# A change to a kernel

A Trainium2 kernel in raw Bass. Each change is traced through the code before it is run; then its result is given, and at the end why.

## The inputs

From the reference program:

~~~python
D_MODEL = 1024
BATCH = 1
SEQ = 256
DEPTH = 2
N_META = 16
EPS = 1e-6
SSD_D_INNER = 2 * D_MODEL
SSD_HEAD_DIM = 64
SSD_HEADS = SSD_D_INNER // SSD_HEAD_DIM
SSD_GROUPS = 8
SSD_HPG = SSD_HEADS // SSD_GROUPS
SSD_STATE = 128
SSD_CONV = 4
SSD_CHUNK = 128
SSD_CONV_DIM = SSD_D_INNER + 2 * SSD_GROUPS * SSD_STATE
SSD_IN_DIM = SSD_D_INNER + SSD_CONV_DIM + SSD_HEADS
MLA_HEADS = 16
MLA_NOPE = 64
MLA_ROPE = 32
MLA_V = 64
MLA_QK = MLA_NOPE + MLA_ROPE
MLA_Q_RANK = 384
MLA_KV_RANK = 256
MLA_IN_DIM = MLA_Q_RANK + MLA_KV_RANK + MLA_ROPE
ROPE_THETA = 10000.0
ATTN_BLOCK = 128
D_FF = 4 * D_MODEL
N_SSD_LAYERS = (DEPTH + 1) // 2
N_MLA_LAYERS = DEPTH // 2
N_MEM = 256
RMS_EPS = 1e-6
N_SUBNORMS = 6
ML_HEADS = 4
ML_QK_DIM = D_MODEL // 2 // ML_HEADS
ML_V_DIM = D_MODEL // ML_HEADS
ML_CHUNK = 64
ML_GATE_CAP = 15.0
ML_IN_WIDTH = 2 * ML_HEADS * ML_QK_DIM + 2 * D_MODEL + 2 * ML_HEADS
SB_HEADS = 16
SB_HEAD_DIM = D_MODEL // SB_HEADS
SB_BLOCK = 128
XA_HEADS = 4
def setup_inputs(seed=0):
    out = dict(first_inputs(seed))
    for name, value in second_inputs(seed + 1).items():
        if name != "x":
            out[name + "_2"] = value
    return out
def setup_inputs(seed=0):
    import zlib
    import numpy as np
    out = dict(_drawn_inputs(seed))
    spreads = {}
    factors = {'ssd_norm': 2.672,
     'mla_q_a_norm': 8.0,
     'mla_kv_a_norm': 8.0,
     'mla_q_norm': 8.0,
     'mla_k_norm': 8.0,
     'mem_norm_gain_2': 28.159,
     'ml_head_gain_2': 51.136,
     'norm_gains_2': 4.818}
    for name, (base, spread) in spreads.items():
        noise = np.random.default_rng([zlib.crc32(name.encode()), seed]).standard_normal(out[name].shape)
        drawn = base * np.exp(spread * noise) if base else spread * noise
        out[name] = __import__('jax').numpy.asarray(drawn.astype(out[name].dtype))
    for name, factor in factors.items():
        out[name] = (out[name] * factor).astype(out[name].dtype)
    return out
~~~

## The kernel

This version passes the check below. Parts that the changes do not touch are left out, as marked.

~~~python
from contextlib import ExitStack
import concourse.bass as bass
from concourse import mybir
ALU = mybir.AluOpType
ACT = mybir.ActivationFunctionType
AX = mybir.AxisListType
F32 = mybir.dt.float32
F32R = mybir.dt.float32r
T1 = 272
T2 = 256
NMETA = 16
TILES = [(0, 16), (16, 128), (144, 128)]
LATENT = (3, 4, 5, 0, 1, 2)
QUART = [(0, 6), (6, 6), (12, 5), (17, 5)]
LOGS = "natural_log_exp_and_others"
EXPS = "exp_and_others"
# ... lines 17 to 23 stand in the diff
               ("qan", 3), ("kvan", 2), ("qn", 1), ("kn", 1), ("kn1", 1), ("memn", 8), ("ng", 96), ("gatb", 1),
               ("hg", 8)]:
    COLS[_n] = (_at, _w)
    _at += _w
NCOL = _at
NFIRST = COLS["ntge"][0]
KC = {
    "dt": 8, "ssd": 8, "ssdo": 8, "up0": 8, "down0": 8, "up1": 8, "down1": 8,
    "mlain": 8, "wqb": 3, "wk": 2, "wv": 8, "mlao": 8,
    "gate": 8, "mlin": 8, "mlo": 8, "sbqkv": 8, "sbo": 8,
    "xq0": 8, "xkv0": 8, "xo0": 8, "xq1": 8, "xkv1": 8, "xo1": 8, "gu0": 8, "gu1": 8,
    "fd0_6": 6, "fd0_5": 5, "fd1_6": 6, "fd1_5": 5,
}
NRAW = 4
NWS = 4
LEAD = 3
LEAD_LO = 2
def make_plan():
    p = [("dt", 0, 0)]
    p += [("ssd", 0, m) for m in range(48)]
    p += [("ssdo", r, m) for r in range(2) for m in range(8)]
    def mlp(l):
        up = [[(f"up{l}", 0, 8 * q + j) for j in range(8)] for q in range(4)]
        down = [[(f"down{l}", q, m) for m in range(8)] for q in range(4)]
        return up[0] + up[1] + down[0] + up[2] + down[1] + up[3] + down[2] + down[3]
    p += mlp(0)
    p += [("mlain", 0, j) for j in LATENT]
    p += [("wk", 0, c) for c in range(8)] + [("wqb", 0, h) for h in range(2)] + [("wv", 0, k) for k in range(2)]
    p += [("wqb", 0, h) for h in range(2, 16)]
    p += [("mlao", 0, m) for m in range(8)]
    p += mlp(1)
    xkv = [[(f"xkv{l}", 0, m) for m in range(16)] for l in range(2)]
    def out(name, fill):
        return [(name, 0, m) for m in range(8)] + fill
    def ffn(l):
        up = [[(f"gu{l}", 0, 2 * (c0 + j) + e) for j in range(n) for e in range(2)] for c0, n in QUART]
        down = [[(f"fd{l}_{n}", q % 2, m) for m in range(8)] for q, (c0, n) in enumerate(QUART)]
        return up[0] + up[1] + down[0] + up[2] + down[1] + up[3] + down[2] + down[3]
    p += [("gate", 0, 0)] + [("mlin", 0, m) for m in range(24)]
    p += xkv[0][0:6] + out("mlo", xkv[0][6:14])
    p += [("xq0", 0, m) for m in range(8)] + xkv[0][14:16] + out("xo0", xkv[1][0:5])
    p += ffn(0) + xkv[1][5:10]
# ... lines 66 to 73 left out
NORMS = {"mix0": ("lnmix", 0, 0, T1), "mlp0": ("lnmlp", 0, 0, T1), "mla": ("lnmix", 1, 0, T1),
         "mlp1": ("lnmlp", 1, NMETA, T2), "ml": ("ng", 0, NMETA, T2), "xa0": ("ng", 2, NMETA, T2),
         "ffn0": ("ng", 4, NMETA, T2), "sb": ("ng", 6, NMETA, T2), "xa1": ("ng", 8, NMETA, T2),
# ... lines 77 to 91 left out
    def then_inc(self, sem, n):
        return self
class Queue:
    def __init__(self, eng):
        self.eng, self.seen, self.i, self.fed, self.tab, self.root = eng, {}, 0, 0, "", None
    def wait_ge(self, sem, n):
        if self.eng is None:
            return
        assert n >= 1, sem.name
        if self.seen.get(sem.name, 0) < n:
            self.seen[sem.name] = n
            self.eng.wait_ge(sem, n)
# ... lines 104 to 108 left out
    def matmul(self, o, l, r, start, stop, skip=False):
        return self.eng.matmul(o, l, r, start=start, stop=stop, skip_group_check=skip) if self.eng else Nothing()
    def transpose(self, o, i, ident):
        return self.eng.transpose(o, i, ident) if self.eng else Nothing()
    def activation(self, o, i, f, scale=1.0, bias=0.0, accum=None):
        if self.eng is None:
            return Nothing()
        if accum is None:
            return self.eng.activation(o, i, f, bias=bias, scale=scale)
        return self.eng.activation(o, i, f, bias=bias, scale=scale, accum_out=accum)
# ... lines 119 to 143 left out
    def mset(self, o, v):
        return self.eng.memset(o, v) if self.eng else Nothing()
    def dma(self, o, i):
        return self.eng.dma_start(o, i) if self.eng else Nothing()
def bc(ap, n):
    return ap.unsqueeze(1).broadcast_to([ap.shape[0], n, ap.shape[1]])
def bl(ap, n):
    return ap.unsqueeze(2).broadcast_to([ap.shape[0], ap.shape[1], n])
def build_program(nc, cpack, xin, memin, W, out):
    with ExitStack() as ctx:
        def sb(name, shape, dt=F32):
            return ctx.enter_context(nc.sbuf_tensor(name, shape, dt))
# ... lines 156 to 158 left out
        def sig(name):
            sigs.append(Sig(sem(name)))
            return sigs[-1]
        cp = sb("cp", [128, NCOL])
        def cc(name, i=0, w=None, p0=0, p1=128):
            a, full = COLS[name]
            return cp[p0:p1, a + i:a + i + (full - i if w is None else w)]
        X = sb("X", [128, 8, T1])
        HNH = sb("HNH", [128, 8, T1], F32R)
        HNL = sb("HNL", [128, 8, T1], F32R)
        ASH = sb("ASH", [128, 16, T1], F32R)
        ASL = sb("ASL", [128, 16, T1], F32R)
        RAW = sb("RAW", [128, NRAW, 1024])
        WH = sb("WH", [128, NWS, 1024], F32R)
        WL = sb("WL", [128, NWS, 1024], F32R)
        SCR = sb("SCR", [128, 16128])
        Rbuf = sb("Rbuf", [128, 6, T1])
        SQ = sb("SQ", [128, 8, T1])
        TMP = sb("TMP", [128, 8, T1])
        MX2 = sb("MX2", [128, 16])
        RM = sb("RM", [128, T2])
# ... lines 180 to 184 left out
        at = [0]
# ... lines 186 to 210 left out
        def act_split(q, i):
            while q.fed < min(i + LEAD + 1, len(PLAN)):
# ... lines 213 to 218 left out
                q.activation(WH[:, j % NWS, 0:n], RAW[:, j % NRAW, 0:n], ACT.Copy).then_inc(*hi(j))
# ... lines 220 to 342 left out
            q.stt(w, w, -0.5 / D, r, ALU.mult, ALU.mult).then_inc(*nw(key, 1))
            q.wait_ge(*nw[key, 1])
            q.stt(r, w, 1.5, r, ALU.add, ALU.mult).then_inc(*rms(key))
        def act_norm(q, key, c, ready, free, d=None):
            gname, gi, t0, T = NORMS[key]
            x = X[:, c, t0:t0 + T]
            q.wait_ge(*ready)
            if free:
                q.wait_ge(*free)
            q.activation(HNH[:, c, 0:T] if d is None else d, x, ACT.Copy, cc(gname, gi * 8 + c, 1)).then_inc(*high(key, c))
            act_square(q, key, c, x, T, ready)
        def dve_norm(q, key, c, h=None, d=None):
            gname, gi, t0, T = NORMS[key]
            if h is None:
                h, d = HNH[:, c, 0:T], HNL[:, c, 0:T]
            q.wait_ge(*high[key, c])
            q.stt(d, X[:, c, t0:t0 + T], cc(gname, gi * 8 + c, 1), h.bitcast(F32), ALU.mult, ALU.subtract).then_inc(*hn(key, c))
        def act_part(q, tag, c, dst, src, free, *ready, scale=1.0):
            for w in ready:
                q.wait_ge(*w)
            if free:
                q.wait_ge(*free)
            q.activation(dst, src, ACT.Copy, scale).then_inc(*ah(tag, c))
        def dve_part(q, tag, c, dst, src, h):
            q.wait_ge(*ah[tag, c])
            q.tt(dst, src, h.bitcast(F32), ALU.subtract).then_inc(*al(tag, c))
        U = carve(2, T1)
        G6 = carve(3, 6, T1)
        YB = carve(2, 2, T1)
        dtT = carve(6, T1)
        dtk = carve(3, 32)
        adk = carve(3, 32)
        acs = carve(3, 32)
        dte = carve(2, 32)
        dec = carve(32)
        aex = carve(1)
        cbm = carve(2, 128)
        xdt = carve(2, 256)
        xdd = carve(2, 256)
        btk = carve(2, 128)
        EE = carve(2, 512)
# ... lines 384 to 391 stand in the diff
        dtd, dta = sig("dt_dve"), sig("dt_act")
        dtp = sig("dt_pe")
        ident, tap, tanh, silu = sig("conv_base"), sig("conv_tap"), sig("tanh"), sig("silu")
        prep_b, prep_a = sig("prep_b"), sig("prep_a")
        cbd, xdtd, xddd, btkd = sig("cb_masked"), sig("xdt"), sig("xdd"), sig("bt")
        cex, cem = sig("c_decay"), sig("c_scaled")
        rel, dexp, weighed = sig("decay_relu"), sig("decay_exp"), sig("weighed")
        yps, sps = sig("y_ps"), sig("state_ps")
        sta0, stv, sta1 = sig("state0"), sig("state1_decayed"), sig("state1")
        ytake, gated, vrow = sig("y_taken"), sig("y_gated"), sig("y_normed")
        def ssd_channel(n):
            g, j = divmod(n, 6)
            return 2 * g + j if j < 2 else (16 + g if j == 2 else 24 + g)
        FIRST = 6
        def ssd_source(n):
            return U[:, n % 2, :] if n < FIRST else bank_of(1 + n)[:, 0:T1]
        def ssd_ready(n):
            return evd[1 + n] if n < FIRST else use[1 + n]
        def ssd_read(n):
            return tap[n, 2] if n % 6 < 4 else silu[n]
        def ssd_cores(n):
            c = [(g, n - 6 * g - 5) for g in range(8) if 1 <= n - 6 * g - 5 <= 13]
            return c[::-1] if n < 48 else c
        def ssd_tile(g, i):
            o, L = TILES[i]
            return o, L, (3 * g + i) % 2
        def before(g, i, n):
            p = 3 * g + i - n
            return divmod(p, 3) if p >= 0 else None
        def pe_dt_core(q, k):
            b = banks[3]
            if k == 0:
                q.wait_ge(*dtd["adt"])
                for i, (o, L) in enumerate(TILES):
                    q.transpose(b[0:L, 64 * i:64 * i + 32], dtT[0:32, 0, o:o + L], cc("ident", 0, 32, 0, 32))
                    t = q.transpose(b[0:L, 64 * i + 32:64 * i + 64], dtT[0:32, 5, o:o + L], cc("ident", 0, 32, 0, 32))
                t.then_inc(*dtp(0))
            else:
                q.wait_ge(*dta["tok"])
                for i, (o, L) in enumerate(TILES):
                    q.matmul(b[0:L, 64 * i:64 * i + 32], cc("tri", 0, L, 0, L), adk[0:L, i, :], True, True)
                    t = q.matmul(b[:, 64 * i + 32:64 * i + 64], cc("ones", 0, 128, 0, L), adk[0:L, i, :], True, True)
                t.then_inc(*dtp(1))
        def pe_prepare(q, g, i):
            o, L, z = ssd_tile(g, i)
            G = G6[:, g % 3]
            b, a = banks[3], banks[4]
            p = before(g, i, 1)
            if p is None:
                q.wait_ge(*dtd["to_end", 1])
                q.wait_ge(*dta["dec"])
            else:
                q.wait_ge(*(btkd[p] if p[1] < 2 else xdtd[p]))
            q.wait_ge(*silu[6 * g + 3])
            q.matmul(b[0:L, 0:L], G[:, 2, o:o + L], G[:, 3, o:o + L], True, True)
            q.transpose(b[0:L, 128:256], G[:, 0, o:o + L], cc("ident"))
            t = q.transpose(b[0:L, 256:384], G[:, 1, o:o + L], cc("ident"))
            if i < 2:
                t = q.transpose(b[0:L, 384:512], G[:, 2, o:o + L], cc("ident"))
# ... lines 451 to 461 stand in the diff
            E4 = EE[:, z, :].rearrange("p (h l) -> p h l", h=4)
            p = before(g, i, 1)
            if p is not None:
                q.wait_ge(*ytake[p])
            q.wait_ge(*weighed[g, i])
            q.wait_ge(*xdtd[g, i])
            if i:
                q.wait_ge(*(sta0[g] if i == 1 else sta1[g]))
                q.wait_ge(*cem[g, i])
            for h in range(4):
                o_ = yb[64 * (h % 2):64 * (h % 2) + 64, 128 * (h // 2):128 * (h // 2) + L]
                t = q.matmul(o_, xdt[0:L, z, 64 * h:64 * h + 64], E4[0:L, h, 0:L], True, i == 0)
                if i:
                    t = q.matmul(o_, STA[:, i - 1, 64 * h:64 * h + 64], CE[:, 128 * h:128 * h + 128], False, True)
            t.then_inc(*yps(g, i))
            if i < 2:
                if i:
                    q.wait_ge(*sta0[g])
                elif g:
                    q.wait_ge(*sta1[g - 1])
                q.wait_ge(*btkd[g, i])
                q.wait_ge(*xddd[g, i])
                q.matmul(sbk[:, 0:256], btk[:, i, :], xdd[:, i, :], True, True).then_inc(*sps(g, i))
        def pe_group_sums(q, key, s, T, free):
            q.wait_ge(*free)
            for c in range(2):
                q.wait_ge(*square[key, c])
                t = q.matmul(SUMS[:, 0:T], cc("ones"), SQ[:, 2 * s + c, 0:T], c == 0, c == 1)
            t.then_inc(*summed(key))
        def pe_ssd_core(q, g, k):
            if k == 1:
                pe_prepare(q, g, 0)
            elif k == 2:
                pe_prepare(q, g, 1)
            elif k == 3:
                pe_apply(q, g, 0)
            elif k == 5:
                pe_apply(q, g, 1)
                pe_prepare(q, g, 2)
            elif k == 7:
                pe_apply(q, g, 2)
            elif k == 11:
# ... lines 504 to 518 left out
                if n in (1, 3):
                    pe_dt_core(q, n // 2)
            ax = as_chunks("ssd", 0, 16, T1)
            for m in range(8):
                for g, k in ssd_cores(48 + m):
                    pe_ssd_core(q, g, k)
                pe_block(q, "ssdo", 0, m, T1, ax[0:8])
            begun = []
            for n in range(56, 61):
                for g, k in ssd_cores(n):
                    pe_ssd_core(q, g, k)
                if n < 59:
                    i = q.block("ssdo", 1, n - 56)
                    pe_bank_free(q, i)
                    q.wait_ge(*lo[i])
                    pe_chunks(q, i, T1, ax[8:16], 0, 6)
                    begun.append(i)
            for m in range(8):
                if m < 3:
                    pe_chunks(q, begun[m], T1, ax[8:16], 6, 8)
                else:
                    pe_block(q, "ssdo", 1, m, T1, ax[8:16])
                pe_feed(q, "mlp0", m, T1, rms["ssd", 7])
        def act_dt(q):
            d = [dtT[0:32, k, :] for k in range(6)]
            q.activation(aex[0:32, :], cc("alog", 0, 1, 0, 32), ACT.Exp).then_inc(*dta("a"))
            q.wait_ge(*evd[0])
            q.activation(d[1], d[0], ACT.Abs, 1.0, cc("dtb", 0, 1, 0, 32)).then_inc(*dta("abs"))
            q.wait_ge(*dta["abs"])
            q.activation(d[1], d[1], ACT.Exp, -1.0).then_inc(*dta("exp"))
            q.wait_ge(*dta["exp"])
            q.activation(d[3], d[1], ACT.Identity, 1.0, cc("one", 0, 1, 0, 32)).then_inc(*dta("1+e"))
            q.activation(d[5], d[0], ACT.Relu, 1.0, cc("dtb", 0, 1, 0, 32)).then_inc(*dta("relu"))
            q.wait_ge(*dta["1+e"])
            q.activation(d[2], d[3], ACT.Ln).then_inc(*dta("ln"))
            q.wait_ge(*dta["ln"])
            q.activation(d[0], d[2], ACT.Exp, -1.0).then_inc(*dta("1/"))
        def act_dt_core(q, k):
            b = banks[3]
            q.wait_ge(*dtp[k])
            if k == 0:
                for i, (o, L) in enumerate(TILES):
# ... lines 561 to 567 stand in the diff
                for i, (o, L) in enumerate(TILES):
                    q.activation(acs[0:L, i, :], b[0:L, 64 * i:64 * i + 32], ACT.Copy).then_inc(*dta("acs", i))
                q.activation(dec[:, :], b[:, 96:128], ACT.Exp).then_inc(*dta("dec"))
                for i in range(2):
# ... lines 572 to 577 stand in the diff
            E4 = EE[:, z, :].rearrange("p (h l) -> p h l", h=4)
            A4 = a[:, :].rearrange("p (h l) -> p h l", h=4)
            if i < 2:
                q.wait_ge(*xdtd[g, i])
                if g:
                    q.wait_ge(*sps[g - 1, i])
                else:
                    q.wait_ge(*spare["btk"])
                q.activation(btk[0:L, i, :], b[0:L, 384:512], ACT.Copy).then_inc(*btkd(g, i))
            q.wait_ge(*prep_a[g, i])
            if i:
                p = (g, 1) if i == 2 else (g - 1, 2)
                if p[0] >= 0:
                    q.wait_ge(*yps[p])
                q.activation(CE[:, :], a[:, :], ACT.Exp).then_inc(*cex(g, i))
            p = before(g, i, 2)
            if p is not None:
                q.wait_ge(*yps[p])
            for h in range(4):
                t = q.activation(E4[0:L, h, 0:L], A4[0:L, h, 0:L], ACT.Relu, -1.0, acs[0:L, i, 4 * g + h:4 * g + h + 1])
            t.then_inc(*rel(g, i))
            q.wait_ge(*rel[g, i])
            q.activation(E4[0:L, :, 0:L], E4[0:L, :, 0:L], ACT.Exp, -1.0).then_inc(*dexp(g, i))
        def act_ssd_core(q, g, k):
            s = g % 2
            key = ("ssd", g)
            if k == 1:
                act_prepare(q, g, 0)
            elif k == 2:
                act_prepare(q, g, 1)
            elif k == 3:
                q.wait_ge(*sps[g, 0])
                if g:
                    q.wait_ge(*yps[g - 1, 1])
                    q.wait_ge(*stv[g - 1])
# ... lines 613 to 619 stand in the diff
            elif k == 11:
                act_table(q, key, row(RG0 + s, T1), T1, 256, vrow[g - 2, 1] if g > 1 else None)
            elif k == 13:
                for c in range(2):
                    act_part(q, "ssd", 2 * g + c, ASH[:, 2 * g + c, 0:T1], TMP[:, 6 + c, 0:T1],
                             use[AT["ssd", 0, FIRST - 1]], vrow[g, c], scale=cc("ssdn", 2 * g + c, 1))
        def act_ssd_item(q, n):
            if n >= 2:
                q.wait_ge(*silu[n - 2])
            q.table(EXPS)
            d = TMP[:, 3 + n % 2, 0:T1]
            if n % 6 < 4:
                q.wait_ge(*tap[n, 2])
                q.activation(d, TMP[:, n % 3, 0:T1], ACT.Tanh).then_inc(*tanh(n))
            else:
                q.wait_ge(*ssd_ready(n))
                q.activation(d, ssd_source(n), ACT.Tanh, 0.5).then_inc(*tanh(n))
        def act_normed(q, c):
            q.wait_ge(*xn[c])
            q.activation(HNH[:, c, 0:T1], SQ[:, c, 0:T1], ACT.Copy, cc("lnmix", c, 1)).then_inc(*nh(c))
        def act_ssd(q):
            q.table(LOGS)
            q.wait_ge(s_cp[0], 16)
            for c in range(8):
                act_norm(q, "mix0", c, (s_x[c // 2], 16), None, ASH[:, 8 + c, 0:T1])
            act_split(q, -LEAD)
            act_table(q, "mix0", row(RST, T1), T1, 1024)
            act_block(q, "dt", 0, 0, T1)
            act_dt(q)
            for n in range(48):
                act_block(q, "ssd", 0, n, T1)
                if n % 6 < 4:
                    ch = ssd_channel(n)
                    q.wait_ge(*halved["b"])
                    q.wait_ge(*ssd_ready(n))
                    if n >= 3:
                        q.wait_ge(*silu[n - 3])
                    q.activation(TMP[:, n % 3, 0:T1], ssd_source(n), ACT.Identity, cc("convw", 96 + ch, 1),
                                 cc("convb", ch, 1)).then_inc(*ident(n))
                if n < 4:
                    act_normed(q, 2 * n)
                    act_normed(q, 2 * n + 1)
# ... lines 662 to 697 left out
        def dve_dt_core(q, k):
            b = banks[3]
            if k == 0:
                q.wait_ge(*dtd["adt"])
                for i, (o, L) in enumerate(TILES):
                    q.scan(dtT[0:32, 3, o:o + L], cc("ones", 0, L, 0, 32), dtT[0:32, 5, o:o + L], 0.0, ALU.mult,
                           ALU.add).then_inc(*acd("scanned", i))
            else:
# ... lines 706 to 711 left out
                q.wait_ge(*aca["high"])
                q.tt(ACS[32:64, :], dtT[0:32, 3, :], ACS[0:32, :].bitcast(F32), ALU.subtract).then_inc(*acd("low"))
# ... lines 714 to 738 left out
            o, L, z = ssd_tile(g, i)
            E4 = EE[:, z, :].rearrange("p (h l) -> p h l", h=4)
            q.wait_ge(*dexp[g, i])
            q.wait_ge(*cbd[g, i])
            q.tt(E4[0:L, :, 0:L], E4[0:L, :, 0:L], bc(cbm[0:L, z, 0:L], 4), ALU.mult).then_inc(*weighed(g, i))
        def dve_take(q, g, i):
            o, L, z = ssd_tile(g, i)
            G, y = G6[:, g % 3], YB[:, g % 2]
            if i == 1:
                q.wait_ge(*sta0[g])
                q.wait_ge(*dta["dec"])
                if g:
                    q.wait_ge(*yps[g - 1, 2])
                q.tt(STA[:, 1, :].rearrange("p (h d) -> p h d", h=4), STA[:, 0, :].rearrange("p (h d) -> p h d", h=4),
                     bl(dec[:, 4 * g:4 * g + 4], 64), ALU.mult).then_inc(*stv(g))
                q.wait_ge(*stv[g])
                q.wait_ge(*sps[g, 1])
                q.tt(STA[:, 1, :], STA[:, 1, :], banks[6][:, 0:256], ALU.add).then_inc(*sta1(g))
            q.wait_ge(*yps[g, i])
            q.wait_ge(*silu[6 * g + 1])
            if g > 1:
                q.wait_ge(*vrow[g - 2, 1])
            for c in range(2):
                t = q.stt(y[:, c, o:o + L], G[:, c, o:o + L], cc("ssdd", 2 * g + c, 1),
                          banks[5][:, 128 * c:128 * c + L], ALU.mult, ALU.add)
            t.then_inc(*ytake(g, i))
        def dve_ssd_core(q, g, k):
            s = g % 2
            key = ("ssd", g)
            y = YB[:, s]
            if k == 1:
                dve_prepare(q, g, 0)
            elif k == 2:
                dve_weigh(q, g, 0)
                dve_prepare(q, g, 1)
            elif k == 3:
                dve_weigh(q, g, 1)
                dve_take(q, g, 0)
            elif k == 5:
                dve_prepare(q, g, 2)
                dve_take(q, g, 1)
            elif k == 6:
# ... lines 781 to 786 stand in the diff
            elif k == 12:
                dve_newton(q, key, row(RG0 + s, T1), SUMS[:, 0:T1], 256, rough[key])
            elif k == 13:
                q.wait_ge(*rms[key])
                if g:
                    q.wait_ge(*al["ssd", 2 * g - 1])
                for c in range(2):
                    q.tt(TMP[:, 6 + c, 0:T1], y[:, c, :], row(RG0 + s, T1), ALU.mult).then_inc(*vrow(g, c))
                for c in range(2):
                    q.wait_ge(*ah["ssd", 2 * g + c])
                    q.stt(ASL[:, 2 * g + c, 0:T1], TMP[:, 6 + c, 0:T1], cc("ssdn", 2 * g + c, 1),
                          ASH[:, 2 * g + c, 0:T1].bitcast(F32), ALU.mult, ALU.subtract).then_inc(*al("ssd", 2 * g + c))
        def dve_silu(q, n):
            q.wait_ge(*tanh[n])
            if n >= 18:
                q.wait_ge(*gated[n // 6 - 3])
            v = TMP[:, n % 3, 0:T1] if n % 6 < 4 else ssd_source(n)
            q.stt(G6[:, n // 6 % 3, n % 6, :], TMP[:, 3 + n % 2, 0:T1], 1.0, v, ALU.add, ALU.mult).then_inc(*silu(n))
        def dve_taps(q, n):
            if n % 6 < 4:
                q.wait_ge(*ident[n])
                for k in range(3):
                    if k:
                        q.wait_ge(*tap[n, k - 1])
                    v = TMP[:, n % 3, 3 - k:T1]
                    q.stt(v, ssd_source(n)[:, 0:T1 - 3 + k], cc("convw", 32 * k + ssd_channel(n), 1), v, ALU.mult,
                          ALU.add).then_inc(*tap(n, k))
        def dve_normed(q, c):
            q.wait_ge(*rms["mix0"])
            q.wait_ge(*summed["mix0"])
            q.tt(SQ[:, c, 0:T1], X[:, c, 0:T1], row(RST, T1), ALU.mult).then_inc(*xn(c))
        def dve_normed_low(q, c):
            q.wait_ge(*nh[c])
            q.stt(HNL[:, c, 0:T1], SQ[:, c, 0:T1], cc("lnmix", c, 1), HNH[:, c, 0:T1].bitcast(F32), ALU.mult,
                  ALU.subtract).then_inc(*nl(c))
        def dve_x(q, name, r, m, ready):
            i, b = dve_block(q, name, r, m, T1)
            q.wait_ge(*use[i])
            if ready:
                q.wait_ge(*ready)
            q.tt(X[:, m, 0:T1], X[:, m, 0:T1], b, ALU.add).then_inc(*evd(i))
        def dve_ssd(q):
            for c in range(8):
                dve_norm(q, "mix0", c, ASH[:, 8 + c, 0:T1], ASL[:, 8 + c, 0:T1])
            dve_split(q, -LEAD_LO)
            dve_newton(q, "mix0", row(RST, T1), SUMS[:, 0:T1], 1024, rough["mix0"])
            i, b = dve_block(q, "dt", 0, 0, T1)
            dve_split(q, 3 - LEAD_LO)
            dve_dt(q, b)
            for n in range(48):
                i, b = dve_block(q, "ssd", 0, n, T1)
                if n < FIRST:
                    q.wait_ge(*use[i])
                    if n >= 2:
                        q.wait_ge(*ssd_read(n - 2))
                    q.tt(U[:, n % 2, :], b, row(RST, T1), ALU.mult).then_inc(*evd(i))
                if n < 4:
                    dve_normed(q, 2 * n)
                    dve_normed(q, 2 * n + 1)
                if n >= 2:
                    dve_silu(q, n - 2)
                if n >= 1:
                    dve_taps(q, n - 1)
                if n < 4:
                    dve_normed_low(q, 2 * n)
                    dve_normed_low(q, 2 * n + 1)
                for g, k in ssd_cores(n):
                    dve_ssd_core(q, g, k)
                if n in (1, 3):
                    dve_dt_core(q, n // 2)
            dve_silu(q, 46)
            dve_silu(q, 47)
            for m in range(8):
                for g, k in ssd_cores(48 + m):
                    dve_ssd_core(q, g, k)
                dve_x(q, "ssdo", 0, m, (s_x[m // 2], 16))
            dve_split(q, AT["ssdo", 0, 7] + 1)
            for n in range(56, 61):
                for g, k in ssd_cores(n):
                    dve_ssd_core(q, g, k)
            for m in range(8):
                dve_x(q, "ssdo", 1, m, evd[AT["ssdo", 0, m]])
                if m:
                    dve_norm(q, "mlp0", m - 1)
        def pool_ssd(q):
# ... lines 872 to 877 stand in the diff
                for g, k in ssd_cores(n):
                    if k in (2, 5):
                        i = 1 if k == 2 else 2
                        o, L = TILES[i]
                        C4 = CE[:, :].rearrange("p (h l) -> p h l", h=4)
                        q.wait_ge(*cex[g, i])
                        q.tt(C4, C4, bc(G6[:, g % 3, 3, o:o + L], 4), ALU.mult).then_inc(*cem(g, i))
            for m in range(8):
                pool_pair(q, "mlp0", m, T1)
        r2 = sig("r_squared")
        sqr = sig("relu_squared")
        xadd = sig("x_added")
        MT = (T1, T2)
        def up_free(l, q4):
            if q4 > 1:
                return use[AT[f"down{l}", q4 - 2, 7]]
            return use[AT["ssdo", 1, 7]] if l == 0 else use[AT["mlao", 0, 7]]
        def mlp_order():
            return [("up", 0), ("up", 1), ("down", 0), ("up", 2), ("down", 1), ("up", 3), ("down", 2), ("down", 3)]
        def pe_mlp(q, l, nxt):
            key = f"mlp{l}"
            xs = hn_chunks(key)
            for kind, q4 in mlp_order():
                for m in range(8):
                    if kind == "up":
                        pe_block(q, f"up{l}", 0, 8 * q4 + m, MT[l], xs)
                        if q4 == 0 and m == 0:
                            pe_rest(q, key, MT[l])
                    else:
                        pe_block(q, f"down{l}", q4, m, MT[l], as_chunks(("up", l, q4), q4 % 2 * 8, 8, MT[l]))
                        if q4 == 3:
                            pe_feed(q, nxt, m, NORMS[nxt][3], rms[key])
        def act_mlp(q, l, nxt):
            key, T = f"mlp{l}", MT[l]
            for kind, q4 in mlp_order():
                if kind == "down" and q4 == 3:
                    q.table(LOGS)
                for m in range(8):
                    if kind == "up":
                        n, c = 8 * q4 + m, q4 % 2 * 8 + m
                        i, b = act_block(q, f"up{l}", 0, n, T)
# ... lines 919 to 977 left out
        at[0] = 0
# ... lines 979 to 991 left out
        RKP = sb("RKP", [128, T1], F32R)
        RSEL = sb("RSEL", [128, 16], F32R)
        LMH = sb("LMH", [128, 2, 32], F32R)
        LML = sb("LML", [128, 2, 32], F32R)
        SQM = sb("SQM", [128, 2, 128])
        IDR = sb("IDR", [128, 128], F32R)
        CMR = sb("CMR", [128, 128], F32R)
# ... lines 999 to 1107 left out
        def pe_key_root(q, h):
            if h:
                q.wait_ge(*kw[h - 1])
            else:
                q.wait_ge(*eva[AT["wk", 0, 7]])
                q.wait_ge(*rkd["low"])
            q.matmul(banks[2][:, 0:T1], RSEL[:, h:h + 1].broadcast_to([128, 128]), RKP[:, :], True, True).then_inc(*bk(h))
# ... lines 1115 to 1239 left out
        def act_lat(q, j):
            act_part(q, "lat", j, ASH[:, j, 0:T1], ql[:, j, :], use[AT["down0", 2, 7]], evd[AT["mlain", 0, j]],
                     scale=cc("qan", j, 1) if j < 3 else cc("kvan", j - 3, 1))
            if j > 2:
                m = ql[:, j, 0:16].unsqueeze(1).broadcast_to([128, 2, 16])
                act_part(q, "meta", j - 3, LMH[:, j - 3, :].rearrange("p (a b) -> p a b", b=16), m, None,
                         scale=cc("kvan", j - 3, 1))
                q.activation(SQM[:, j - 3, :].rearrange("p (a b) -> p a b", b=16),
                             ql[:, j, 0:16].unsqueeze(1).broadcast_to([128, 8, 16]), ACT.Square)
# ... lines 1249 to 1273 left out
        def act_transposed(q, p):
# ... lines 1275 to 1277 left out
            q.activation(PT1[:, p % 2, :], banks[5][:, :], ACT.Copy).then_inc(*pt1(p))
        def act_transposed_rest(q, p):
# ... lines 1280 to 1282 left out
            q.activation(PT2[:, p % 2, 0:256], banks[6][:, 0:256], ACT.Copy)
            q.wait_ge(*cleared["PT2"])
            q.activation(PT2[0:32, p % 2, 256:512], banks[6][0:32, 256:512], ACT.Copy).then_inc(*pt2(p))
# ... lines 1286 to 1293 left out
        def act_mla(q):
            q.table(LOGS)
            q.activation(IDR[:, :], cc("ident"), ACT.Copy).then_inc(*maskr("ident"))
            q.activation(CMR[:, :], cc("cmask"), ACT.Copy).then_inc(*maskr("mask"))
            q.activation(RSEL[:, :], cc("rsel"), ACT.Copy).then_inc(*maskr("selectors"))
# ... lines 1299 to 1310 left out
            for c in range(8):
# ... lines 1312 to 1315 left out
                q.activation(Kt[0:64, 2 * c + 1, :], b[64:128, :], ACT.Copy)
# ... lines 1317 to 1329 left out
            q.activation(RKP[0:16, :], RK[0:16, 1, :], ACT.Copy).then_inc(*rka("high"))
# ... lines 1331 to 1360 left out
        def dve_low_lat(q, j):
# ... lines 1362 to 1364 left out
            if j > 2:
                q.wait_ge(*ah["meta", j - 3])
                q.stt(LML[:, j - 3, :].rearrange("p (a b) -> p a b", b=16),
                      ql[:, j, 0:16].unsqueeze(1).broadcast_to([128, 2, 16]), cc("kvan", j - 3, 1),
# ... lines 1369 to 1449 left out
        def dve_mla(q):
# ... lines 1451 to 1497 left out
            q.tt(RKP[32:48, :], RK[0:16, 1, :], RKP[0:16, :].bitcast(F32), ALU.subtract).then_inc(*rkd("low"))
# ... lines 1499 to 1538 left out
        def pool_mla(q):
            q.mset(RKP[:, :].bitcast(F32), 0.0).then_inc(*rkz(0))
            q.mset(vmt, 0.0).then_inc(*cleared("vmt"))
            q.mset(PT2[:, :, 256:512], 0.0).then_inc(*cleared("PT2"))
# ... lines 1543 to 1558 left out
        at[0] = 0
# ... lines 1560 to 1568 left out
        NEXT = {"mlo": "xa0", "xo0": "ffn0", "fd0": "sb", "sbo": "xa1", "xo1": "ffn1", "fd1": None}
        GAIN = {"mlo": 1, "xo0": 3, "fd0": 5, "sbo": 7, "xo1": 9, "fd1": 11}
        HNFREE = {"xa0": ("mlin", 0, 23), "ffn0": ("xq0", 0, 7), "sb": ("gu0", 0, 43), "xa1": ("sbqkv", 0, 23),
                  "ffn1": ("xq1", 0, 7)}
        LAST = {"ml": ("down1", 3, 7), "xa0": ("mlin", 0, 23), "ffn0": ("xq0", 0, 7), "sb": ("fd0_5", 1, 7),
# ... lines 1574 to 1631 left out
        def act_fill_end(q, kind, l, m):
            if kind == "k":
# ... lines 1634 to 1637 left out
                q.activation(KM[:, m, :], bank_of(i)[:, 0:T2], ACT.Copy).then_inc(*eva(i))
# ... lines 1639 to 1643 left out
            for t in range(2):
                q.activation(VM[:, t, 256 * m:256 * m + 256], bank_of(i + t)[:, 0:256], ACT.Copy).then_inc(*eva(i + t))
# ... lines 1646 to 1771 left out
        at[0] = base
# ... lines 1773 to 1800 left out
        def pe_ml_core(q, h, k):
            s = h % 2
            E = E3[:, s, :]
            if k == 0:
                sel = cc("ident", h, 1).broadcast_to([128, 128])
# ... lines 1806 to 1903 left out
        def act_mlstm(q):
            act_block(q, "gate", 0, 0, T2)
            act_table(q, "ml", row(RST, T2), T2, 1024, r2[1])
            for n in range(24):
# ... lines 1908 to 1915 left out
                if j == 3:
# ... lines 1917 to 1921 left out
                    for t in range(2):
                        q.activation(vtk2[:, h % 2, t, :], bank_of(i - 1 + t)[:, 0:256], ACT.Copy,
# ... lines 1924 to 2044 left out
        def pool_mlstm(q):
# ... lines 2046 to 2056 left out
            q.mset(gt[:, 4:6, :], 0.0).then_inc(*gzero(0))
# ... lines 2058 to 2065 left out
        at[0] = base
# ... lines 2067 to 2138 left out
        def act_xa_core(q, l, h, k):
# ... lines 2140 to 2148 left out
            elif k == 1:
# ... lines 2150 to 2152 left out
                q.activation(PX[:, s].rearrange("p j q -> p (j q)"), banks[5][:, :], ACT.Copy).then_inc(*xp(l, h))
# ... lines 2154 to 2344 left out
        at[0] = base
# ... lines 2346 to 2356 left out
        def pe_sb_core(q, c, k):
# ... lines 2358 to 2381 left out
            else:
                if c:
                    q.wait_ge(*al["sb", c - 1])
# ... lines 2385 to 2392 left out
        def pe_sb(q):
            xs = hn_chunks("sb")
            for n in range(24):
                pe_block(q, "sbqkv", 0, n, T2, xs)
                if n == 0:
                    pe_rest(q, "sb", T2)
# ... lines 2399 to 2405 left out
            pe_post(q, "sbo", as_chunks("sb", 0, 8, T2), rms["sb"])
            pe_post_norm(q, "sbo")
        def act_sb_core(q, c, k):
# ... lines 2409 to 2425 left out
            else:
                act_part(q, "sb", c, ASH[:, c, 0:T2], banks[6][:, 0:T2], use[AT["fd0_5", 0, 7]], sbo[c, 1])
        def act_sb(q):
            q.table(LOGS)
            for n in range(24):
                act_block(q, "sbqkv", 0, n, T2)
                if n == 0:
                    act_table(q, "sb", row(RST, T2), T2, 1024, evd[AT[LAST["sb"]]])
# ... lines 2434 to 2444 left out
        def dve_sb_core(q, c, k):
# ... lines 2446 to 2461 left out
            else:
                dve_part(q, "sb", c, ASL[:, c, 0:T2], banks[6][:, 0:T2], ASH[:, c, 0:T2])
        def dve_sb(q):
            R = row(RST, T2)
            dve_norm(q, "sb", 7)
            for n in range(24):
# ... lines 2468 to 2470 left out
                if n == 0:
                    dve_newton(q, "sb", R, SUMS[:, 0:T2], 1024, rough["sb"])
                    q.wait_ge(*rms["sb"])
# ... lines 2474 to 2586 left out
def kernel(**inputs):
# ... lines 2588 to 2595 left out
    def padded(w, m, at=0):
        o = np.zeros((w.shape[0], m), np.float32)
# ... lines 2598 to 2607 left out
    arr["ssd"] = lay(np.concatenate(cols, 1), 1, 8)
# ... lines 2609 to 2614 left out
    arr["mlain"] = lay(np.concatenate([wm[:, 0:640], np.zeros((1024, 64), np.float32), kp, kp[:, 16:32],
                                       kp[:, 0:16]], 1), 1, 8)
    wq = f["mla_w_q_b"][0].reshape(384, 16, 96)
    arr["wqb"] = lay(np.concatenate([wq, wq[:, :, 80:96], wq[:, :, 64:80]], 2).reshape(384, 2048), 1, 3)
# ... lines 2619 to 2623 left out
    gw = np.zeros((1024, 128), np.float32)
# ... lines 2625 to 2631 left out
    arr["mlin"] = lay(np.concatenate(cols, 1), 1, 8)
# ... lines 2633 to 2639 left out
    for l in range(2):
# ... lines 2641 to 2643 left out
        arr[f"xkv{l}"] = np.concatenate([lay(kv[:, 0:1024], 1, 8), vv], 1)
# ... lines 2645 to 2650 left out
    C = np.zeros((128, NCOL), np.float32)
    def put(name, a, i=0, p0=0):
        c = COLS[name][0] + i
        C[p0:p0 + a.shape[0], c:c + a.shape[1]] = a
    def colm(v):
        return v.reshape(-1, 128).T
    j = np.arange(128)
    put("eps", np.full((128, 1), 1e-6, np.float32))
    put("one", np.ones((128, 1), np.float32))
    put("ident", np.eye(128, dtype=np.float32))
    le = (j[:, None] <= j[None, :]).astype(np.float32)
    lt = (j[:, None] < j[None, :]).astype(np.float32)
    put("tri", le)
    put("ntge", -(j[:, None] >= j[None, :]).astype(np.float32))
    put("nones", -np.ones((128, 128), np.float32))
    put("ones", np.ones((128, 128), np.float32))
    one = np.ones((128, 128), np.float32)
    put("m384", np.concatenate([le, one, le], 1))
    put("s384", np.concatenate([lt, one, lt], 1))
    neg = np.where(lt > 0, 0.0, -1e30).astype(np.float32)
    put("n384", np.concatenate([neg, 0 * one, neg], 1))
    put("cmask", np.where(j[None, :] <= j[:, None], 0.0, -1e30).astype(np.float32))
    sel = np.zeros((128, 142), np.float32)
    sel[0:64, 14] = 1.0
    sel[64:128, 15] = 1.0
    put("sel2", sel)
    bdm = np.zeros((128, 128), np.float32)
    bdm[0:16, 0:64] = 1.0
    bdm[16:32, 64:128] = 1.0
    put("bdm", bdm)
    rsel = np.zeros((128, 16), np.float32)
    rsel[0:16] = np.eye(16)
    rsel[32:48] = np.eye(16)
    put("rsel", rsel)
    put("i384", np.full((128, 1), 1.0 / 384, np.float32))
    put("i256", np.full((128, 1), 1.0 / 256, np.float32))
    inv = (1.0 / (np.float32(10000.0) ** (np.arange(0, 32, 2, dtype=np.float32) / np.float32(32)))).astype(np.float32)
    ang = (np.arange(T1, dtype=np.float32)[:, None] * inv[None, :]).astype(np.float32)
    put("cs", np.concatenate([np.ones((64, T1), np.float32), np.cos(ang).T, np.cos(ang).T, -np.sin(ang).T,
                              np.sin(ang).T], 0))
    put("onerow", np.ones((128, 256), np.float32))
    for l in range(2):
        put("lnmix", colm(f["ln_mix"][l]), 8 * l)
        put("lnmlp", colm(f["ln_mlp"][l]), 8 * l)
        for i in range(6):
            put("ng", colm(f["norm_gains_2"][l, i]), 8 * (6 * l + i))
    for k in range(4):
# ... lines 2698 to 2704 stand in the diff
    put("ssdd", np.broadcast_to(d[:, 1][None, :], (64, 16)), 0, 64)
    put("ssdn", colm(f["ssd_norm"][0]))
    put("qan", colm(f["mla_q_a_norm"][0]))
    put("kvan", colm(f["mla_kv_a_norm"][0]))
    swap = list(range(96)) + list(range(80, 96)) + list(range(64, 80))
    put("qn", f["mla_q_norm"][0][swap][:, None])
    put("kn", f["mla_k_norm"][0][swap][:, None])
    put("kn1", np.concatenate([f["mla_k_norm"][0][0:64], np.ones(64, np.float32)])[:, None])
    put("memn", colm(f["mem_norm_gain_2"]))
    put("gatb", f["ml_b_gate_2"][0][0:4, None])
    put("gatb", f["ml_b_gate_2"][0][4:8, None], 0, 32)
    put("hg", colm(f["ml_head_gain_2"][0]))
    def feat(a):
        return np.ascontiguousarray(a.T.reshape(8, 128, a.shape[0]).transpose(1, 0, 2))
    x_all = feat(np.concatenate([f["meta_tokens"], f["x"][0]], 0))
    mem = feat(f["mem_2"][0])
    nc = bacc.Bacc("TRN2", target_bir_lowering=False, num_devices=1, dynamic_dma_scratch_size=1024)
    arrays = {"in_cpack": C, "in_x": x_all, "in_mem": mem}
    for n, a in arr.items():
        arrays["in_w_" + n] = a
    ap = {n: nc.dram_tensor(n, list(a.shape), mybir.dt.float32, kind="ExternalInput").ap() for n, a in arrays.items()}
    out = nc.dram_tensor("out_0", [128, 8, T2], mybir.dt.float32, kind="ExternalOutput").ap()
    W = {n: ap["in_w_" + n] for n in arr}
    build_program(nc, ap["in_cpack"], ap["in_x"], ap["in_mem"], W, out)
    r = run_kernel(nc, [arrays], core_ids=[0])
    o = r.results[0]["out_0"]
    return np.ascontiguousarray(o.transpose(2, 1, 0).reshape(1, T2, 1024))
~~~

## The check

Each version is built for the chip and then run in the instruction-level simulator with its race detector on. The run must end, and the outputs must be finite and agree with the reference within bounds. A version can fail by a data race, a semaphore race, a deadlock, NaN or inf, wrong values, a read of memory that it has not written, or a refusal by the build. The simulator fills memory that was never written with NaN and refuses most reads of bytes that still belong to an earlier tile. The race detector takes semaphore waits and drains, with what follows from them, as order. Queue order serves between TensorE's matmuls and transposes, except in the row-tile case below; on another engine it does not order a compute instruction's write after an earlier compute instruction's read, whatever the distance. It also counts as data races, when nothing orders them, two engines on one PSUM bank and 32-partition quadrant, reads included; two matmuls from different row tiles of one tiling mode into one bank and quadrant; and two Pool instructions in which different Q7 cores both read or both write the same 16 partitions, the cores being counted from each operand's start partition. A wait on an engine's compute instruction covers its earlier compute instructions. Most reads of SBUF or PSUM bytes last written under another tensor's name are refused, padding included.

## Change 1, to the kernel above

~~~diff
--- before.py
+++ after.py
@@ -17,7 +17,7 @@
 COLS = {}
 _at = 0
 for _n, _w in [("eps", 1), ("one", 1), ("lnmix", 16), ("ones", 128), ("ident", 128), ("tri", 128), ("convw", 128),
-               ("convb", 32), ("dtb", 1), ("dsel", 32), ("alog", 1), ("ssdd", 16), ("ssdn", 16), ("lnmlp", 16),
+               ("convb", 32), ("dtb", 1), ("dsel", 12), ("alog", 1), ("ssdd", 16), ("ssdn", 16), ("lnmlp", 16),
                ("ntge", 128), ("nones", 128),
                ("m384", 384), ("s384", 384), ("n384", 384), ("cmask", 128), ("sel2", 142), ("bdm", 128),
                ("i384", 1), ("i256", 1), ("rsel", 16), ("cs", 272), ("onerow", 256),
@@ -384,8 +384,10 @@
         CE = carve(512)
         STA = carve(2, 256)
         ACS = sb("ACS", [64, T1], F32R)
-        DSEL = sb("DSEL", [64, 32], F32R)
+        DSEL = sb("DSEL", [128, 8], F32R)
+        HROW = sb("HROW", [128, 4, T1], F32R)
         halved = sig("conv_halved")
+        hclear = sig("head_rows_cleared")
         spare = sig("spare_state_rows")
         xn, nh, nl = sig("x_normed"), sig("xn_high"), sig("xn_low")
         acd, aca = sig("decay_rows_dve"), sig("decay_rows_act")
@@ -451,11 +453,10 @@
             t.then_inc(*prep_b(g, i))
             if p is not None:
                 q.wait_ge(*rel[p])
-            q.wait_ge(*acd["low"])
-            for h in range(4):
-                t = q.matmul(a[:, 128 * h:128 * h + L], DSEL[:, 4 * g + h:4 * g + h + 1].broadcast_to([64, 128]),
-                             ACS[:, o:o + L], True, True)
-            t.then_inc(*prep_a(g, i))
+            q.wait_ge(*aca["rows"])
+            q.wait_ge(*hclear[0])
+            q.matmul(a[:, :].rearrange("p (h l) -> p h l", h=4)[:, :, 0:L], DSEL[:, g:g + 1].broadcast_to([128, 128]),
+                     HROW[:, :, o:o + L], True, True).then_inc(*prep_a(g, i))
         def pe_apply(q, g, i):
             o, L, z = ssd_tile(g, i)
             yb, sbk = banks[5], banks[6]
@@ -561,7 +562,7 @@
                     q.activation(adk[0:L, i, :], b[0:L, 64 * i + 32:64 * i + 64], ACT.Copy)
                     t = q.activation(dtk[0:L, i, :], b[0:L, 64 * i:64 * i + 32], ACT.Copy)
                 t.then_inc(*dta("tok"))
-                q.activation(DSEL[:, :], cc("dsel", 0, 32, 0, 64), ACT.Copy).then_inc(*aca("selectors"))
+                q.activation(DSEL[:, :], cc("dsel", 0, 8), ACT.Copy).then_inc(*aca("selectors"))
                 q.wait_ge(*acd["scanned", 2])
                 q.activation(ACS[0:32, :], dtT[0:32, 3, :], ACT.Copy).then_inc(*aca("high"))
             else:
@@ -572,6 +573,10 @@
                     L = TILES[i][1]
                     q.wait_ge(*dtd["to_end", i])
                     q.activation(dte[0:L, i, :], dte[0:L, i, :], ACT.Exp).then_inc(*dta("dte", i))
+                q.wait_ge(*acd["low"])
+                for h in range(4):
+                    t = q.activation(HROW[0:64, h, :], ACS[:, :].bitcast(F32), ACT.Copy, cc("dsel", 8 + h, 1, 0, 64))
+                t.then_inc(*aca("rows"))
         def act_prepare(q, g, i):
             o, L, z = ssd_tile(g, i)
             b, a = banks[3], banks[4]
@@ -613,7 +618,7 @@
                 q.activation(STA[:, 0, :], banks[6][:, 0:256], ACT.Copy).then_inc(*sta0(g))
             elif k == 5:
                 act_prepare(q, g, 2)
-            elif k == 9:
+            elif k == 10:
                 for c in range(2):
                     q.wait_ge(*gated[g])
                     q.activation(SQ[:, 2 * s + c, 0:T1], YB[:, s, c, :], ACT.Square).then_inc(*square(key, c))
@@ -781,6 +786,7 @@
                 dve_weigh(q, g, 2)
             elif k == 8:
                 dve_take(q, g, 2)
+            elif k == 9:
                 q.wait_ge(*ytake[g, 2])
                 q.wait_ge(*silu[6 * g + 5])
                 q.stt(y[:, :, :], y[:, :, :], 0.5, G6[:, g % 3, 4:6, :], ALU.mult, ALU.mult).then_inc(*gated(g))
@@ -872,6 +878,9 @@
             q.wait_ge(s_cp[0], 16)
             q.ts(cc("convw"), cc("convw"), 0.5, ALU.mult).then_inc(*halved("w"))
             q.ts(cc("convb"), cc("convb"), 0.5, ALU.mult).then_inc(*halved("b"))
+            q.wait_ge(*halved["b"])
+            q.mset(HROW[64:128, :, :].bitcast(F32), 0.0).then_inc(*hclear(0))
+            q.wait_ge(*hclear[0])
             q.mset(btk[:, 0, :], 0.0).then_inc(*spare("btk"))
             q.mset(xdd[:, 0, :], 0.0).then_inc(*spare("xdd"))
             for n in range(61):
@@ -2698,7 +2707,9 @@
         put("convw", colm(f["ssd_conv_w"][0, k]), 32 * k)
     put("convb", colm(f["ssd_conv_b"][0]))
     put("dtb", f["ssd_dt_bias"][0][:, None])
-    put("dsel", np.concatenate([np.eye(32, dtype=np.float32)] * 2, 0))
+    head = np.arange(64) % 32
+    put("dsel", (head[:, None] // 4 == np.arange(8)[None, :]).astype(np.float32))
+    put("dsel", (head[:, None] % 4 == np.arange(4)[None, :]).astype(np.float32), 8)
     put("alog", f["ssd_a_log"][0][:, None])
     d = f["ssd_d"][0].reshape(16, 2)
     put("ssdd", np.broadcast_to(d[:, 0][None, :], (64, 16)), 0, 0)
~~~

### Trace

1. The hunks in order.
- COLS: "dsel" shrinks from 32 to 12 columns; later columns of `cp` shift by name.
- `DSEL` becomes [128, 8] F32R; new `HROW` [128, 4, 272] F32R; new signal `hclear`.
- `pe_prepare`: four K=64 matmuls into banks[4] become one K=128 matmul with 3-D operands; the waits become `aca["rows"]` and `hclear[0]` in place of `acd["low"]`.
- `act_dt_core` k=0: the `DSEL` copy covers 128 partitions, 8 columns.
- `act_dt_core` k=1: four scaled copies ACS → `HROW[0:64, h, :]`, signal `aca("rows")`.
- `act_ssd_core`: the Square step moves from k=9 to k=10.
- `dve_ssd_core`: gating moves from k=8 to k=9.
- `pool_ssd`: memset of `HROW[64:128]` between two new waits.
- Host: two selector blocks in "dsel".

2. Values. Row p of ACS (p<64) holds head p%32, high part in 0:32 and low part in 32:64. `HROW[p,h,l] = ACS[p,l]·(p%32%4==h)` and `DSEL[p,g] = (p%32//4==g)`. The sum over p keeps head 4g+h only: g=0,h=0 gives rows 0 and 32; g=3,h=2 gives rows 14 and 46; g=7,h=3 gives rows 31 and 63. The old matmul picked the same two rows. Scales of 0 or 1 are exact, and ACS values were already written as F32R. Output columns are 128h+l, as `A4` and `CE` read them.

3. Are partitions 64:128 defined? `C = np.zeros(...)` leaves "dsel" rows 64:128 at zero and `DSEL[:, :]` copies all 128. The memset clears `HROW[64:128, :, :]` over all 272 columns, so 0·0 is added and no NaN enters. "dsel" still stands before "ntge", so it lies below `NFIRST`; the DMA lines are left out. Host widths: 8 columns at offset 0, 4 at offset 8, total 12.

4. Matmul shape. Tile 0 has L=16: moving [128,4,16], N=64, output strided in runs of 16. Tiles 1 and 2 have L=128: N=512 fp32, 2 KiB, exactly one bank, which the Trainium skill, "PSUM — Partial Sum Buffer", allows as the maximum for one matmul. `HROW[:, :, 144:272]` ends at T1=272. Offsets 0, 16, 144 and step 272 are element-aligned, and partitions come from dim 0. It is one matmul with start and stop, and nothing accumulates later. Tile 0 leaves columns 16:128 of each head untouched as before, and `CE` reads the whole bank only for i>0. The Trainium skill does not say whether a float32r matmul restricts 3-D patterns.

5. Who writes each operand before PE reads? `DSEL` is written in `act_dt_core` k=0 and `HROW[0:64]` in k=1 on the same engine. PE's `wait_ge(*aca["rows"])` names the last of the four copies, and the check lets a wait cover earlier instructions of that engine. The `HROW` copies read `ACS[32:64]` after `wait_ge(*acd["low"])`. `ACS[0:32]` is ScalarE's own write, ordered because VectorE's low write follows `wait_ge(*aca["high"])`. The removed PE wait on `acd["low"]` follows transitively, and PE no longer reads ACS. The scale columns of `cp` are behind `q.wait_ge(s_cp[0], 16)` in `act_ssd`. `HROW` is written once per half under its own name.

6. Can the new waits cycle? ScalarE waits `acd["low"]` at the end of k=1. On VectorE the low write sits in the else branch of `dve_dt_core` (n=3) and needs `aca["high"]` from ScalarE k=0. Lines 706 to 711 are left out. The printed neighbour, ScalarE's wait on `dtd["to_end", i]`, precedes the new wait. The ScalarE signals named there ("acs", "dec", "high") are issued before the new wait. PE first waits on "rows" at n=6 (g=0, k=1), after `pe_dt_core` at n=1 and 3. `aca` counts go selectors, high, rows in issue order on one queue.

7. Pool neighbours. Before the memset comes `q.ts(cc("convb"), ...)` on partitions 0:128, where core 4 writes 64:80. The memset starts at partition 64, so by the check's counting core 0 writes 64:80. `q.wait_ge(*halved["b"])` orders them, and also covers the "convw" instruction. After it `btk[:, 0, :]` is written from partition 0, and `q.wait_ge(*hclear[0])` closes that pair and all later ones. The Trainium skill, "GPSIMD Engine Reference", warns that queue order does not hold the cores apart; both sides here carry semaphore waits. Clearing an F32R tensor through `.bitcast(F32)` on Pool into SBUF has a 4-byte dtype and no PSUM operand. The two halves of `HROW` are disjoint partitions.

8. Gating at k=9. `gated[g]` now issues at VectorE n=6g+14. `dve_silu(m)` runs at n=m+2 and waits `gated[m//6-3]` for m≥18: m=18 at n=20 needs gated[0] from n=14; m=42 at n=44 needs gated[4] from n=38; m=47 needs the same. Each is earlier on the queue. Its own wait `silu[6g+5]` is issued at n=6g+7. For g=7, n=56 falls in `range(56, 61)` on VectorE, with k=9..13. Signal order stays g ascending. `dve_take(g+2, 0)` at n=6g+20 waits `vrow[g, 1]`, which comes after gating.

9. Square at k=10. ScalarE step n=6g+15 waits `gated[g]` from VectorE step 6g+14, still one step... corrected: before the change ScalarE k=9 waited VectorE k=8, and now k=10 waits k=9, the same lag of one. PE `pe_group_sums` at k=11 waits `square[key, c]`, a lag of one instead of two. For n<48 the order at ScalarE step n is (g+1, k=4), an empty case, then (g, k=10). VectorE up to step n−1 depends on ScalarE items of step n−1 or earlier: `dve_silu(n-3)` needs `tanh[n-3]`, and `dve_weigh(g+1,1)` needs `dexp` from k=2. No cycle shows.

10. The tail. g=6 squares at n=51 and g=7 at n=57. VectorE step 56 follows `dve_x` for m=7, which needs PE block ("ssdo",0,7), ScalarE step 55 or earlier. PE at n=56, 57 runs chunks 0..5 of `ax[8:16]` (groups 4 to 6); at n=58 group sums wait `square` from ScalarE 57. ScalarE 57 needs only VectorE 56. The ScalarE tail loop is in left-out lines 662 to 697; g=7 k=13 already required n=60, so k=10 is within its reach.

11. SQ reuse. The write of `SQ[:, 2s+c]` for group g follows PE's read for g−2 through summed → `rms` → `vrow[g-2,1]` → `dve_take` → `gated[g]`. A later issue keeps that chain. For g=0 and 1 the earlier `xn` users finish on VectorE at n<4, before `gated`. The later "mlp0" squares come after step 60.

12. Space. `HROW` adds 4·272·4 = 4352 B and `DSEL` drops 96 B; `cp` drops 80 B. Printed tensors: cp about 2,634 columns ≈ 10.5 KB; X, HNH, HNL 26,112; ASH, ASL 34,816; RAW, WH, WL 49,152; SCR 64,512; Rbuf 6,528; SQ, TMP 17,408; RM, ACS, RKP, HROW and small ones about 10.3 KB. The sum is about 219.4 KB. The Trainium skill, "SBUF — State Buffer", gives 229,376 B per partition, and this kernel sets the scratch to 1024 B. About 8.9 KB remains for any tensors in left-out lines, so the total cannot be formed exactly.

13. Weighing. No printed line yields a race, cycle or wrong value. The riskiest new access is the Pool memset from partition 64, closed by `q.wait_ge(*halved["b"])` and `q.wait_ge(*hclear[0])`, followed by the PE read of `HROW`, closed by `aca["rows"]` and `hclear[0]`. Possible but unshown faults are a build refusal over the float32r 3-D matmul or over space. The forecast is a pass.

Verdict before the run: it passes the check (chance of passing: 72 in 100).

### Result

The version passed the check. It also gave the right result on a Trainium2 chip.

## Why change 1 passed

A near version failed with a data race:

~~~text
RaceCondition: Serialization hazard (Pool instruction with Q7 core 4 writing SBUF partitions 64-79 then Pool instruction with Q7 core 0 writing SBUF partitions 64-79): the earlier instruction is Pool instruction #7 and engine Pool is only synchronized with Pool instructions through #4 when the current instruction issues; two Q7 cores both reading, or both writing, the same 16 SBUF partitions at the same time can corrupt data and hang the Pool engine (seen on trn2 hardware). Make the Pool engine wait for the earlier instruction's completion before it issues the current one.
Earlier instruction:
[cut]
~~~

From that version to this one:

~~~diff
--- before.py
+++ after.py
@@ -879,5 +879,7 @@
             q.ts(cc("convw"), cc("convw"), 0.5, ALU.mult).then_inc(*halved("w"))
             q.ts(cc("convb"), cc("convb"), 0.5, ALU.mult).then_inc(*halved("b"))
+            q.wait_ge(*halved["b"])
             q.mset(HROW[64:128, :, :].bitcast(F32), 0.0).then_inc(*hclear(0))
+            q.wait_ge(*hclear[0])
             q.mset(btk[:, 0, :], 0.0).then_inc(*spare("btk"))
             q.mset(xdd[:, 0, :], 0.0).then_inc(*spare("xdd"))
~~~

The fragile place is the new Pool memset in `pool_ssd`. The check counts Q7 cores from each operand's start partition and refuses two Pool instructions in which different cores write the same 16 partitions without order. `q.mset(HROW[64:128, :, :].bitcast(F32), 0.0)` starts at partition 64, so core 0 writes 64-79. Its neighbours start at partition 0, where core 4 writes 64-79.

The near version lacked both waits. Its message names an earlier core 4 write and a later core 0 write to partitions 64-79. That order fits a scaling before the memset, likely `q.ts(cc("convb"), ...)` or the `convw` one; the earlier instruction is cut. `q.wait_ge(*halved["b"])` closes it and covers both scalings. `q.wait_ge(*hclear[0])` closes the reverse pair with the `btk` and `xdd` memsets; its removal alone was not run.

The rule comes from the message, which reports corruption and hangs on trn2. The Trainium skill, "GPSIMD Engine Reference", agrees that consecutive Pool instructions are no barrier between cores.

Values hold because rows 4g+h and 32+4g+h are selected and `dsel` rows 64:128 are zero. The chip run gave the right result.

The trace in hindsight. Step 7 decided it: it counted cores from partition 64, found the core 4 against core 0 pair, and named both waits. Step 12 miscounted `cp`: the printed widths add up to `NCOL` = 3097, not about 2,634, so `cp` takes 12,388 B, the printed sum is about 221.2 KB and about 7.2 KB remains instead of 8.9 KB. Step 6 rested on left-out lines of `dve_dt_core`, step 10 on the left-out ScalarE tail loop, and step 3 on unseen DMA lines. The result settles the two open doubts: the build accepted the float32r matmul with 3-D operands at N=512, and `HROW` (4352 B per partition) fit in SBUF. The chip run confirms the values of step 2.

To carry over. When a change adds a Pool instruction whose operand starts at another partition than those of its Pool neighbours, count the Q7 cores from each start partition. Check for a semaphore wait or a drain both before and after it wherever different cores both read or both write the same 16 partitions.
